# A change to a kernel

A Trainium2 kernel in Tile. Each change is traced through the code before it is run; then its result is given, and at the end why.

## The inputs

From the reference program:

~~~python
D_MODEL = 1024
BATCH = 1
SEQ = 1024
DEPTH = 1
EPS = 1e-6
CHUNK = 128
GM_GROUPS = 8
GM_GROUP_DIM = 64
GM_WIDTH = GM_GROUPS * GM_GROUP_DIM
WINDOW = 128
Q_HEADS = 8
KV_HEADS = 2
Q_PER_KV = Q_HEADS // KV_HEADS
HEAD_DIM = 64
ATTN_WIDTH = Q_HEADS * HEAD_DIM
KV_WIDTH = KV_HEADS * HEAD_DIM
REL_BUCKETS = 32
REL_MAX_EXACT = REL_BUCKETS // 2
REL_MAX_DIST = 128
N_GROUPS_MOE = 4
EXPERTS_PER_GROUP = 4
N_EXPERTS = N_GROUPS_MOE * EXPERTS_PER_GROUP
TOP_K = 2
EXPERT_FF = 512
MASK_VALUE = -1e30
SPLIT_SIZES = (GM_WIDTH, GM_WIDTH, ATTN_WIDTH, KV_WIDTH, KV_WIDTH, D_MODEL, D_MODEL)
SPLIT_POINTS = tuple(int(v) for v in np.cumsum(SPLIT_SIZES)[:-1])
IN_WIDTH = int(sum(SPLIT_SIZES))
kernel_name = "hybrid_gmlp_swa_sink_hiermoe_block"
_drawn_inputs = setup_inputs
def setup_inputs(seed: int = 0) -> dict:
    key = jax.random.key(seed)
    ks = jax.random.split(key, 20)
    f32 = jnp.float32
    nrm = lambda k, shape, scale: jax.random.normal(k, shape, f32) * scale
    L = DEPTH
    return {
        "x": jax.random.normal(ks[0], (BATCH, SEQ, D_MODEL), f32),
        "attn_norm_g": 1.0 + nrm(ks[1], (L, D_MODEL), 0.02),
        "w_in": nrm(ks[2], (L, D_MODEL, IN_WIDTH), D_MODEL ** -0.5),
        "gm_v_norm_g": 1.0 + nrm(ks[3], (L, GM_WIDTH), 0.02),
        "gm_w_spatial": nrm(ks[4], (L, GM_GROUPS, CHUNK, CHUNK), CHUNK ** -0.5),
        "gm_b_spatial": 1.0 + nrm(ks[5], (L, GM_GROUPS, CHUNK), 0.02),
        "attn_sinks": nrm(ks[6], (L, Q_HEADS), 0.5),
        "rel_bias": nrm(ks[7], (REL_BUCKETS, Q_HEADS), 0.5),
        "w_proj_a": nrm(ks[8], (L, GM_WIDTH, D_MODEL), GM_WIDTH ** -0.5),
        "w_proj_b": nrm(ks[9], (L, ATTN_WIDTH, D_MODEL), ATTN_WIDTH ** -0.5),
        "w_out": nrm(ks[10], (L, D_MODEL, D_MODEL), D_MODEL ** -0.5),
        "ffn_norm_g": 1.0 + nrm(ks[11], (L, D_MODEL), 0.02),
        "router_group_w": nrm(ks[12], (L, D_MODEL, N_GROUPS_MOE), D_MODEL ** -0.5),
        "router_group_b": nrm(ks[13], (L, N_GROUPS_MOE), 0.01),
        "router_expert_w": nrm(ks[14], (L, N_GROUPS_MOE, D_MODEL, EXPERTS_PER_GROUP), D_MODEL ** -0.5),
        "router_expert_b": nrm(ks[15], (L, N_GROUPS_MOE, EXPERTS_PER_GROUP), 0.01),
        "expert_w_gate": nrm(ks[16], (L, N_EXPERTS, D_MODEL, EXPERT_FF), D_MODEL ** -0.5),
        "expert_w_up": nrm(ks[17], (L, N_EXPERTS, D_MODEL, EXPERT_FF), D_MODEL ** -0.5),
        "expert_w_down": nrm(ks[18], (L, N_EXPERTS, EXPERT_FF, D_MODEL), EXPERT_FF ** -0.5),
        "final_norm_g": 1.0 + nrm(ks[19], (D_MODEL,), 0.02),
    }
def setup_inputs(seed=0):
    import zlib
    import numpy as np
    out = dict(_drawn_inputs(seed))
    spreads = {}
    factors = {'attn_norm_g': 2.819,
     'gm_v_norm_g': 25.859,
     'gm_b_spatial': 14.624,
     'attn_sinks': 49.842,
     'router_group_b': 42.664,
     'router_expert_b': 64.0,
     'final_norm_g': 8.038,
     'ffn_norm_g': 8.0}
    for name, (base, spread) in spreads.items():
        noise = np.random.default_rng([zlib.crc32(name.encode()), seed]).standard_normal(out[name].shape)
        drawn = base * np.exp(spread * noise) if base else spread * noise
        out[name] = __import__('jax').numpy.asarray(drawn.astype(out[name].dtype))
    for name, factor in factors.items():
        out[name] = (out[name] * factor).astype(out[name].dtype)
    return out
~~~

## The kernel

This version passes the check below. Parts that the changes do not touch are left out, as marked.

~~~python
import math
from contextlib import ExitStack
import concourse.bass as bass
import concourse.tile as tile
from concourse import mybir
from concourse._compat import with_exitstack
from concourse.masks import make_identity
F32 = mybir.dt.float32
F32R = mybir.dt.float32r
BF16 = mybir.dt.bfloat16
I32 = mybir.dt.int32
AF = mybir.ActivationFunctionType
ALU = mybir.AluOpType
AX = mybir.AxisListType
PSUM = bass.MemoryType.PSUM
DRAM = bass.MemoryType.DRAM
P = 128
H = P // 2
S = 1024
D = 1024
KT = D // P
NT = S // P
HT = 4
HS = HT * P
NH = 8
HD = 64
GM = 512
NG = 8
NE = 16
NGRP = 4
FF = 512
FK = FF // P
EPS = 1e-6
NEG = -1e30
CAP = S
XW = D + 8
NOWHERE = 1 << 20
C_U, C_V, C_Q, C_K, C_VV, C_GA, C_GB = 0, 512, 1024, 1536, 1664, 1792, 2816
RSQRT_C2 = (2.0 ** (-26 / 27), 2.0 ** (-8 / 9), 2.0 ** (-2 / 3))
AHEAD = {('k', 1): (3, 4), ('k', 2): (5,), ('f1', 5): (6, 7), ('f1', 7): (8,), ('y', 0): (9, 10), ('y', 1): (11,)}
LATE = (5, 6, 7)
FIRST = 3
ORDER_AT = {("k", 2), ("y", 2)}
AHEAD_0 = {('f1', 5): (0, 1, 2), ('f1', 7): (3, 4, 5), ('y', 0): (6, 7, 8, 9), ('y', 1): (10, 11)}
BESIDE = {
    ("k", 1), ("k", 2), ("k", 3), ("f1", 5), ("f1", 7), ("y", 0), ("y", 1),
}
POOL_LO = (8, 9, 10, 11)
RSQRT_SEED = float(0x5F3759DF) - 2.0**31 - 13 / 27 * 2.0**23
def dram_ap(ap, offset, dims):
    return bass.AP(tensor=ap.tensor, offset=ap.offset + offset, ap=dims)
@with_exitstack
def kernel_body(
    ctx: ExitStack,
    tc: tile.TileContext,
    x: bass.AP,
    attn_norm_g: bass.AP,
    w_in: bass.AP,
    gm_v_norm_g: bass.AP,
    gm_w_spatial: bass.AP,
    gm_b_spatial: bass.AP,
# ... lines 62 to 80 left out
):
# ... lines 82 to 91 left out
    dram = ctx.enter_context(tc.tile_pool(name="dram", bufs=1, space=DRAM))
    xs_d = dram.tile([NE * CAP, XW], F32, name="xs_d")
    h_d = dram.tile([S, D], F32, name="h_d")
    bias_d = dram.tile([NH, 384], F32, name="bias_d")
    const = ctx.enter_context(tc.tile_pool(name="const", bufs=1))
    small = ctx.enter_context(tc.tile_pool(name="small", bufs=2))
    rawp = ctx.enter_context(tc.tile_pool(name="rawp", bufs=3))
    ringp = ctx.enter_context(tc.tile_pool(name="ringp", bufs=5))
    t4 = ctx.enter_context(tc.tile_pool(name="t4", bufs=6))
    slots = ctx.enter_context(tc.tile_pool(name="slots", bufs=12))
    ps = ctx.enter_context(tc.tile_pool(name="ps", bufs=1, space=PSUM))
    def tmp4(shape, dt, name):
        t = t4.tile([P, XW], F32, tag="t4", name=name)
        n = math.prod(shape[1:])
        v = t[0 : shape[0], 0:n]
        if dt != F32:
            v = v.bitcast(dt)
        if len(shape) > 2:
            names = " ".join("abc"[: len(shape) - 1])
            v = v.rearrange(
                f"p ({names}) -> p {names}", **dict(zip("abc", shape[1:]))
            )
        return v
    t2_pool = []
    def tmp2(name):
        return t2_pool[-1].tile([P, 512], F32, tag="t2", bufs=len(t2_pool) + 1, name=name)
    def slot8(shape, dt, name):
        return slots.tile(shape, dt, tag="s8", name=name)
    def ps_mm(name):
        return ps.tile([P, 512], F32, tag="mm", bufs=4, name=name)
    def ps_tp(name):
        return ps.tile([P, 512], F32, tag="tp", bufs=2, name=name)
    def ps_sc(name):
        return ps.tile([P, 512], F32, tag="sc", bufs=2, name=name)
    ident = const.tile([P, P], F32, name="ident")
    make_identity(nc, ident)
    def split_hi_lo(hi, lo, src, scale=None):
        if scale is None:
            nc.scalar.activation(hi, src, AF.Copy)
            nc.vector.tensor_tensor(lo, src, hi, ALU.subtract)
        else:
            nc.scalar.activation(hi, src, AF.Copy, scale=scale)
            nc.vector.scalar_tensor_tensor(lo, src, scale, hi, ALU.mult, ALU.subtract)
    def granule(name, srcs, lo=nc.vector):
        raw = rawp.tile([P, 1024], F32, tag="raw", name=f"raw_{name}")
        for view, src in srcs:
            nc.sync.dma_start(view(raw), src)
        w = ringp.tile([P, 2, 1024], F32R, tag="w", name=f"w_{name}")
        nc.scalar.activation(w[:, 0, :], raw, AF.Copy)
        lo.tensor_tensor(w[:, 1, :], raw, w[:, 0, :], ALU.subtract)
        return w
    def mm3(acc, lhi, llo, rhi, rlo, start, stop):
        nc.tensor.matmul(acc, lhi, rhi, start=start, stop=False)
        nc.tensor.matmul(acc, lhi, rlo, start=False, stop=False)
        nc.tensor.matmul(acc, llo, rhi, start=False, stop=stop)
    def rsqrt_steps(dst, src, n, name):
        y = small.tile([P, n], I32, tag=f"rs_y{n}", name=f"{name}_y")
        yield nc.vector.tensor_scalar(y, src.bitcast(I32), -0.5, RSQRT_SEED, ALU.mult, ALU.add)
        z = y[:].bitcast(F32)
        for i, c2 in enumerate(RSQRT_C2):
            t = small.tile([P, n], F32, tag=f"rs_t{n}", name=f"{name}_t{i}")
# ... lines 153 to 158 left out
            if i < 2:
                nxt = small.tile([P, n], F32, tag=f"rs_n{n}", name=f"{name}_n{i}")[:]
            yield nc.vector.scalar_tensor_tensor(nxt, t, -3.0 * c2, z, ALU.add, ALU.mult)
            z = nxt
    def rsqrt(*args):
        for _ in rsqrt_steps(*args):
            pass
    def rms_rstd(src, junk, name):
        ssq = small.tile([P, 1], F32, tag="ssq", name=f"{name}_ssq")
        nc.scalar.activation(junk, src, AF.Square, accum_out=ssq)
        ms = small.tile([P, 1], F32, tag="ms", name=f"{name}_ms")
        nc.vector.tensor_scalar(ms, ssq, 1.0 / D, EPS, ALU.mult, ALU.add)
        rstd = small.tile([P, 1], F32, tag="rstd", name=f"{name}_rstd")
        rsqrt(rstd[:], ms[:], 1, name)
        return rstd
    first_rows_of = [0, CAP]
    def first_row(p):
        if p == len(first_rows_of):
            first_rows_of.append(
                nc.values_load(
                    base_i[0:1, p : p + 1], engines=[mybir.EngineType.SP],
                    min_val=0, max_val=(NE - 1) * CAP,
                )
            )
        return first_rows_of[p]
    class Granules:
        def __init__(self):
            self.raw = []
            self.split_tiles = []
        def srcs(self, g):
            p, k = divmod(g, 12)
            if k < KT:
                rows = bass.ds(first_row(p) + k * P, P)
                return [(lambda r: r[:, 0:FF], wg[rows, :]), (lambda r: r[:, FF : 2 * FF], wu[rows, :])]
            return [(lambda r: r, wd[bass.ds(first_row(p) // 2 + (k - KT) * P, P), :])]
        def load(self, g):
            if g >= 12 * NE:
                return
            assert g == len(self.raw)
            if g >= 3 and g % 9 in (0, 1):
                raw = moe.tile([P, 1024], F32, tag="raw", name=f"raw_e{g}")[:]
            elif g < 3 or g % 9 in (3, 4, 5):
                raw = rawp.tile([P, 1024], F32, tag="raw", name=f"raw_e{g}")[:]
            else:
                raw = tmp4([P, 1024], F32, f"raw_e{g}")
            for view, src in self.srcs(g):
                nc.sync.dma_start(view(raw), src)
            self.raw.append(raw)
        def take(self, g):
            assert g == len(self.split_tiles)
            if g % 15 in (5, 7, 9, 11, 13):
                w = ringp.tile([P, 2, 1024], F32R, tag="w", name=f"w_e{g}")
            else:
                w = slot8([P, 2, 1024], F32R, f"w_e{g}")
            self.split_tiles.append(w)
        def fill(self, g, pool_lo=(), later=None):
            w, k = self.split_tiles[g], g % 12
            raw, hi, low = self.raw[g], w[:, 0, :], w[:, 1, :]
            if k < KT:
                f = g2T[:, k : k + 1]
                nc.scalar.activation(hi, raw, AF.Copy, scale=f)
                def lo():
                    nc.vector.scalar_tensor_tensor(low, raw, f, hi, ALU.mult, ALU.subtract)
            else:
                nc.scalar.activation(hi, raw, AF.Copy)
                eng = nc.gpsimd if k in pool_lo else nc.vector
                def lo():
                    eng.tensor_tensor(low, raw, hi, ALU.subtract)
            if later is None:
                lo()
            else:
                later.append(lo)
        def split(self, g, *args, **kw):
            if g < 4:
                self.load(g)
            self.take(g)
            self.fill(g, *args, **kw)
            if g >= 12:
                self.load(g + 9)
    granules = Granules()
    region = ExitStack()
    def load_consts():
        nc.scalar.dma_start(sinks, attn_sinks[0].partition_broadcast(P))
        nc.scalar.dma_start(misc, c_misc.partition_broadcast(P))
        nc.scalar.dma_start(
            bsT, gm_b_spatial[0].rearrange("g t -> t g"), allow_slow_non_contiguous=True
        )
        nc.scalar.dma_start(rbias[:, 0:4], router_group_b[0].partition_broadcast(P))
        nc.scalar.dma_start(
            rbias[:, 4:20], router_expert_b[0].rearrange("g e -> (g e)").partition_broadcast(P)
# ... lines 249 to 258 left out
    def setup_consts():
# ... lines 260 to 271 left out
        nc.vector.tensor_scalar(iota_h, iota_p, float(H), None, ALU.add)
        slot = tmp4([P, P], I32, "slot")
        nc.gpsimd.iota(slot, pattern=[[1, P]], base=0, channel_multiplier=0)
        nc.vector.tensor_copy(islot, slot)
    nsinks = const.tile([P, NH], F32, name="nsinks")
    sinks = const.tile([P, NH], F32, name="sinks")
    rbias = const.tile([P, 20], F32, name="rbias")
    bsT = const.tile([P, NG], F32, name="bsT")
    rw = const.tile([P, KT, 20], F32, name="rw")
    misc = const.tile([P, 48], F32, name="misc")
# ... lines 282 to 284 left out
    ones_b = const.tile([P, P], BF16, name="ones_b")
    up_b = const.tile([P, P], BF16, name="up_b")
    g2T = const.tile([P, KT], F32, name="g2T")
    ids = const.tile([P, NT], I32, name="ids")
    islot = const.tile([P, P], BF16, name="islot")
    iotas = const.tile([P, 2], F32, name="iotas")
    iota_p, iota_h = iotas[:, 0:1], iotas[:, 1:2]
    ecum = const.tile([P, NE], BF16, name="ecum")
    cnt_i = const.tile([P, NE], I32, name="cnt_i")
    dup_i = const.tile([P, NE], I32, name="dup_i")
    dup2_i = const.tile([P, NE], I32, name="dup2_i")
    start_i = const.tile([P, NE], I32, name="start_i")
    base_i = const.tile([P, NE], I32, name="base_i")
    own = const.tile([P, NE, 4], F32, name="own")
    moe = None
    with ExitStack() as dctx:
        dense = dctx.enter_context(tc.tile_pool(name="dense", bufs=1))
        t2_pool.append(dense)
        k2 = [dense.tile([P, 5 * P], F32R, name=f"k2{g}") for g in range(2)]
        klo = dense.tile([P, 5 * P], F32R, name="klo")
        vt = dense.tile([P, 5, 2, P], F32R, name="vt")
        bias = dense.tile([P, NH, 2 * P], F32, name="bias")
        def setup_bias():
            rb = small.tile([32, NH], F32, tag="rb", bufs=1, name="rb")
            nc.scalar.dma_start(rb, rel_bias)
            bk = tmp4([32, 384], F32, "bk")
            nc.scalar.dma_start(bk, c_bucket)
            mrow = tmp4([NH, 384], F32, "mrow")
            nc.scalar.dma_start(mrow, c_maskrow.partition_broadcast(NH))
            pb = ps_sc("ps_bias")
# ... lines 315 to 318 left out
            for hh in range(2):
                r = tmp4([P, 4, 2 * P], F32, f"r{hh}")
                nc.scalar.dma_start(
                    r, dram_ap(bias_d[:], hh * 4 * 384, [[1, P], [384, 4], [1, 2 * P]])
# ... lines 323 to 325 left out
        def reverse_bias(rs):
            nc.gpsimd.tensor_scalar(nsinks, sinks, -1.0, None, ALU.mult)
            anti = tmp4([P, P], F32, "anti")
            nc.gpsimd.memset(anti, 0.0)
            nc.gpsimd.affine_select(
# ... lines 331 to 344 left out
        def setup_ws(hf):
            wsT = slot8([P, 2, NG, P], F32R, f"wsT_{hf}")
            for hh in range(2):
                w = tmp4([P, 4, P], F32, f"ws{hh}_{hf}")
                nc.scalar.dma_start(
                    w, gm_w_spatial[0, 4 * hh : 4 * hh + 4].rearrange("g t s -> t g s")
# ... lines 351 to 364 left out
        def load_gB(src, name):
            g = tmp4([P, D], F32, name)
            nc.scalar.dma_start(g, src.partition_broadcast(P))
            return g
        def proj_T(acc, w, xh):
            for k in range(KT):
                mm3(
                    acc, w[:, 0, k, :], w[:, 1, k, :], xh[0][k // 4][:, k % 4, :], xh[1][k // 4][:, k % 4, :],
                    k == 0, k == KT - 1,
                )
        def col_granule(name, c0):
            return granule(
                name,
                [(lambda r: r[:].rearrange("p (k c) -> p k c", c=P),
                  w_in[:, c0 : c0 + P].rearrange("(k p) c -> p k c", p=P))],
            )[:].rearrange("p s (k c) -> p s k c", c=P)
        def row_granule(name, src, c0, i, lo=nc.vector):
            g = granule(
                f"{name}{i}",
                [(lambda r: r[:].rearrange("p (k c) -> p k c", c=512),
                  src[2 * i * P : (2 * i + 2) * P, c0 : c0 + 512].rearrange("(k p) c -> p k c", p=P))],
                lo,
            )
            return g[:].rearrange("p s (k c) -> p s k c", c=512)
        def row_granules(name, src, c0):
            return [row_granule(name, src, c0, i) for i in range(4)]
        def proj_rows(acc, lhi, llo, gs):
            for k in range(KT):
                g = gs[k // 2]
                mm3(acc, lhi(k), llo(k), g[:, 0, k % 2, :], g[:, 1, k % 2, :], k == 0, k == KT - 1)
        def normed_input(hf, got):
            n0 = hf * HT
            xts = {}
            def load(i):
                xts[i] = tmp4([P, D], F32, f"x_{n0 + i}")
                nc.sync.dma_start(xts[i], x[(n0 + i) * P : (n0 + i + 1) * P, :])
            load(0)
            gB1 = load_gB(attn_norm_g[0], f"gB1_{hf}")
            xh = [
# ... lines 404 to 406 left out
            for i in range(HT):
                n = n0 + i
                xn = tmp4([P, D], F32, f"xn_{n}")
                rstd = rms_rstd(xts[i], xn, f"n1_{n}")
                nc.vector.scalar_tensor_tensor(xn, xts[i], rstd, gB1, ALU.mult, ALU.mult)
                if i + 1 < HT:
                    load(i + 1)
                yield
                for q in range(2):
# ... lines 416 to 424 left out
                yield
            gmg = got["gmg"] = tmp4([P, GM], F32, f"gmg_{hf}")
            nc.scalar.dma_start(gmg, gm_v_norm_g[0].partition_broadcast(P))
        def first_input():
# ... lines 429 to 440 left out
        def second_input():
            got = {}
            for _ in normed_input(1, got):
                pass
            return got["xh"], got["gmg"], None
        def half(hf, xh, gmg, gs):
# ... lines 447 to 451 left out
            for i in range(HT):
# ... lines 453 to 462 left out
                st = small.tile([P, 6], F32, tag="bst", name=f"bst_{hf}_{i}")
                nc.vector.bn_stats(st, gv)
                mv = small.tile([P, 2], F32, tag="mv", name=f"mv_{hf}_{i}")
                nc.vector.bn_aggr(mv, st)
                ve = small.tile([P, 1], F32, tag="ve", name=f"ve_{hf}_{i}")
                nc.vector.tensor_scalar(ve, mv[:, 1:2], EPS, None, ALU.add)
                rs = small.tile([P, 1], F32, tag="lnrs", name=f"lnrs_{hf}_{i}")
# ... lines 470 to 555 left out
            def attn_probs(i, g):
# ... lines 557 to 561 left out
                gp = halves[g]
                sc = tmp4([P, 4, 2 * P], F32, f"sc_{n}_{g}")
                nm = small.tile([P, 4], F32, tag="nm", name=f"nm_{n}_{g}")
                den = small.tile([P, 4], F32, tag="den", name=f"den_{n}_{g}")
# ... lines 566 to 583 left out
                es = small.tile([P, 4], F32, tag="es", name=f"es_{n}_{g}")
# ... lines 585 to 587 left out
                rden = small.tile([P, 4], F32, tag="rden", name=f"rden_{n}_{g}")
# ... lines 589 to 594 left out
            def attn_values(i, g, sc):
# ... lines 596 to 599 left out
                for kb in range(nk):
                    pt = ps_tp(f"ps_pt_{n}_{g}_{kb}")
                    for c in range(4):
                        nc.tensor.transpose(
                            pt[:, c * P : (c + 1) * P], sc[:, c, kb * P : (kb + 1) * P], ident
                        )
                    pT = tmp4([P, 2, 512], F32R, f"pT_{n}_{g}_{kb}")
                    split_hi_lo(pT[:, 0, :], pT[:, 1, :], pt)
                    vb = i + kb + (2 - nk)
                    for part in range(2):
                        nc.tensor.matmul(
                            pv, vt[:, vb, g, :], pT[:, part, :],
                            start=kb + part == 0, stop=kb == nk - 1 and part == 1,
                        )
                b = tmp4([P, 4, P], F32, f"b_{n}_{g}")[gp]
                pv = pv[:].rearrange("p (c t) -> p c t", t=P)
                nc.scalar.activation(b, pv[other], AF.Copy)
                nc.vector.tensor_tensor(b, pv[gp], b, ALU.add)
                split_hi_lo(bT[0][gp, :, tiles[i]], bT[1][gp, :, tiles[i]], b)
            def gate(br, j, c_gate):
                w = col_granule(f"g{br}{j}_{hf}", c_gate + j * P)
                acc = ps_mm(f"ps_g{br}{j}_{hf}")
                proj_T(acc, w, xh)
                th = tmp2(f"th{br}{j}_{hf}")
                return th, nc.scalar.activation(th, acc, AF.Tanh, scale=0.5)
            def proj(br, j, wp, srcT):
                acc = ps_mm(f"ps_p{br}{j}_{hf}")
                pc = slice((j % 2) * P, (j % 2 + 1) * P)
                for k in range(4):
                    mm3(
                        acc, wp[:, 0, k, pc], wp[:, 1, k, pc], srcT[0][:, k, :], srcT[1][:, k, :],
                        k == 0, k == 3,
                    )
                return acc
            def wp_granule(br, j):
                cs = slice(j * P, (j + 2) * P)
                if br == "a":
                    srcs = [(lambda r: r[:].rearrange("p (k c) -> p k c", c=2 * P),
                             w_proj_a[:, cs].rearrange("(k p) c -> p k c", p=P))]
                else:
                    srcs = [
                        (lambda r, g=g: r[g * HD : (g + 1) * HD, :].rearrange("p (k c) -> p k c", c=2 * P),
                         w_proj_b[g * 256 : (g + 1) * 256, cs].rearrange("(k p) c -> p k c", p=HD))
                        for g in range(2)
                    ]
                return granule(f"p{br}{j}_{hf}", srcs)[:].rearrange("p s (k c) -> p s k c", c=2 * P)
# ... lines 646 to 675 left out
            if hf == 1:
                nonlocal moe
                dctx.close()
                moe = ctx.enter_context(tc.tile_pool(name="moe", bufs=2))
                t2_pool.append(moe)
            hs = [slot8([P, 2, D], F32, f"h{i}_{hf}") for i in range(2)]
            for i in range(HT):
                nc.sync.dma_start(hs[i // 2][:, i % 2, :], x[(t0 + i) * P : (t0 + i + 1) * P, :])
            xh_next = None
            ssq = small.tile([P, 2, HT], F32, tag="ssq4", name=f"ssq4_{hf}")
            lg = small.tile([P, 2, HT, 20], F32, tag="lg", bufs=1, name=f"lg_{hf}")
            for nh in range(2):
                gs = row_granules(f"wo{nh}_{hf}_", w_out, nh * 512)
                for i in range(HT):
                    acc = ps_mm(f"ps_o_{hf}_{nh}_{i}")
                    proj_rows(
                        acc, lambda k: ms[k // 4][0][:, k % 4, tiles[i]],
                        lambda k: ms[k // 4][1][:, k % 4, tiles[i]], gs,
                    )
                    h = hs[i // 2][:, i % 2, nh * 512 : (nh + 1) * 512]
                    nc.vector.tensor_tensor(h, acc, h, ALU.add)
                    last = hf == 1 and nh == 1
                    if last and i < 2:
                        granules.split(2 * i)
                        granules.split(2 * i + 1)
                    if last and i == 1:
                        for g in range(4, 12):
                            granules.load(g)
                    if last and i == HT - 1:
                        region.enter_context(
                            tc.manual_schedule(
                                engines={mybir.EngineType.DVE, mybir.EngineType.Activation}
                            )
                        )
                    pl = logits(t0 + i, nh, h, ssq[:, nh, i : i + 1])
                    routed = {i: i for i in range(HT)} if hf == 1 else {1: 0, 3: 2}
                    if nh == 0 or i not in routed:
                        nc.vector.tensor_copy(lg[:, nh, i, :], pl)
                    else:
# ... lines 715 to 718 left out
                        )
                        if last and i == HT - 2:
                            while next(steps) != t0 + first:
                                pass
                            waiting = steps
                        else:
                            both = [waiting, steps] if last and i == HT - 1 else [steps]
                            for _ in take_turns(*both):
                                pass
                if hf == 0 and nh == 0:
                    xh_next = second_input()
            return xh_next
        def logits(n, nh, h, ssq):
# ... lines 732 to 734 left out
            for k in range(4):
                nc.tensor.transpose(pt[:, k * P : (k + 1) * P], h[:, k * P : (k + 1) * P], ident)
            hT = tmp2(f"hT_{n}_{nh}")
            nc.scalar.activation(hT, pt, AF.Copy)
            pl = ps_sc(f"ps_l_{n}_{nh}")
            for k in range(4):
                nc.tensor.matmul(
                    pl[:, 0:20], hT[:, k * P : (k + 1) * P], rw[:, 4 * nh + k, :],
                    start=(k == 0), stop=(k == 3),
                )
            return pl[:, 0:20]
        def small_tile(shape, tag, n):
            return small.tile([P, *shape], F32, tag=tag, name=f"{tag}_{n}")
        def take_turns(*chains):
            chains = list(chains)
            while chains:
                for c in list(chains):
                    if next(c, chains) is chains:
                        chains.remove(c)
                    else:
                        yield
        def first_max(mx, oh, vals, name):
            full = list(oh.shape)
            tag = "g" if name[0] == "g" else "e"
            wide = (slice(None),) * (len(full) - 1) + (None,)
            t = small.tile(full, F32, tag=f"ft_{tag}", name=f"ft_{name}")
            r = small.tile(full[:-1], F32, tag=f"fr_{tag}", name=f"fr_{name}")
            d = desc4[(slice(None),) + (None,) * (len(full) - 2) + (slice(None),)].to_broadcast(full)
            yield nc.vector.tensor_reduce(mx, vals, AX.X, ALU.max)
            yield nc.vector.tensor_tensor(t, vals, mx[wide].to_broadcast(full), ALU.is_ge)
            yield nc.vector.tensor_tensor(t, t, d, ALU.mult)
            yield nc.vector.tensor_reduce(r, t, AX.X, ALU.max)
            yield nc.vector.tensor_tensor(oh, t, r[wide].to_broadcast(full), ALU.is_equal)
        def place(i, hl, oh):
            if i == 0:
                xlate.extend(ps_mm(f"ps_late_{nh}") for nh in range(2))
            for nh in range(2):
                cs = slice(nh * 512, (nh + 1) * 512)
                for j in range(2):
                    nc.tensor.matmul(
                        xlate[nh], oh, hl[:, j, cs], start=(i + j == 0), stop=(i + j == len(LATE))
                    )
        def route(n, hs, ssq, lg, pl):
            T = len(hs)
# ... lines 779 to 785 left out
            if n == LATE[-1]:
                for i, parts in enumerate(late):
                    place(i, *parts)
            rows = []
            for i, h in enumerate(hs):
                row, r = tmp4([P, XW], F32, f"row_{n + i}"), rstd[:, i : i + 1]
                rows.append(row)
                if n + i in LATE:
# ... lines 794 to 796 left out
                if n + i in LATE:
                    oh = small.tile([P, P], F32R, tag="place", name=f"place_{n}")
# ... lines 799 to 802 left out
                nc.gpsimd.tensor_copy(row[:, D + 4 : D + 5].bitcast(I32), ids[:, n + i : n + i + 1])
                nc.gpsimd.memset(row[:, D + 5 : XW], 0.0)
            l = small_tile([T, 20], "l", n)
            el, gl = small_tile([4 * T, 4], "el", n), small_tile([T, 4], "gl", n)
# ... lines 807 to 825 left out
            eb = small.tile([P, T, NE], BF16, tag="eb", name=f"eb_{n}")
# ... lines 827 to 834 left out
            def expert_onehot(j, oh):
                nc.vector.tensor_tensor(
                    eoh[:, j].rearrange("p t (g e) -> p (t g) e", e=4), oh,
                    gohw[:, :, None].to_broadcast([P, 4 * T, 4]), ALU.mult,
                )
# ... lines 840 to 878 left out
            si = small.tile([P, 2, T], I32, tag="si", name=f"si_{n}")
            def places():
# ... lines 881 to 888 left out
                if n == LATE[-1]:
                    place(len(late) - 1, *late[-1])
                for j in range(2):
                    yield nc.vector.tensor_tensor(sp[:, j], eoh[:, j], rk, ALU.mult)
# ... lines 893 to 924 left out
        def clear_queues(j):
            if j == 0:
                zero = tmp4([P, XW], F32, "zero")
                nc.gpsimd.memset(zero, 0.0)
                nc.gpsimd.memset(zero[:, D + 4 : D + 5].bitcast(I32), NOWHERE)
                zeros.append(zero)
            for e in (2 * j, 2 * j + 1):
                nc.scalar.dma_start(xs_d[e * CAP : e * CAP + P, :], zeros[0])
# ... lines 933 to 938 left out
        one = small.tile([P, 1], F32, tag="one", bufs=1, name="one")
# ... lines 940 to 949 left out
    def order_experts():
        def square_tile(name):
            t = tmp2(name)
            return t[:, 0 : NE * NE].rearrange("p (a b) -> p a b", b=NE)
        def row_tile(shape, tag, n):
            return small.tile([P, *shape], F32, tag=tag, name=f"{tag}_{n}")
        def inner(v):
            return v[:, None, :].to_broadcast([P, NE, NE])
        def outer(v):
            return v[:, :, None].to_broadcast([P, NE, NE])
        key = row_tile([NE], "rk", "key")
        nc.vector.scalar_tensor_tensor(key, cnt, float(NE * CAP), ebase, ALU.mult, ALU.subtract)
        for e in range(2):
            nc.vector.memset(key[:, e : e + 1], float((4 - e) * S * NE * CAP))
        big = square_tile("big")
        nc.vector.tensor_tensor(big, inner(key), outer(key), ALU.is_gt)
        rank = row_tile([NE], "el", "rank")
        nc.vector.tensor_reduce(rank, big, AX.X, ALU.add)
        at = square_tile("at")
        nc.vector.tensor_tensor(at, inner(rank), outer(rank_at), ALU.is_equal)
        base = row_tile([NE], "cw", "base")
        nc.vector.tensor_tensor(big, at, inner(ebase), ALU.mult)
        nc.vector.tensor_reduce(base, big, AX.X, ALU.add)
        nc.vector.tensor_copy(base_i, base)
        yield
        nc.vector.tensor_tensor(big, at, inner(cnt), ALU.mult)
        nc.vector.tensor_reduce(cnt, big, AX.X, ALU.add)
        nc.vector.tensor_copy(cnt_i[:, 2:NE], cnt[:, 2:NE])
        nc.vector.tensor_reduce(
            own[:, 2:NE], at[:, 2:NE].rearrange("p a (g e) -> p a e g", e=4), AX.X, ALU.add
        )
        place_tables(slice(2, NE), base)
        yield
    def place_tables(ps, base):
        n = ps.stop - ps.start
        cn = cnt[:, ps]
        st = small.tile([P, n], F32, tag="el2", name=f"st_{n}")
        nc.vector.tensor_scalar(st, cn, float(-P), 0.0, ALU.add, ALU.max)
        nc.vector.tensor_tensor(start_i[:, ps], st, base[:, ps], ALU.add)
        dup = small.tile([P, n], F32, tag="oh1", name=f"dup_{n}")
        nc.vector.tensor_scalar(dup, cn, float(P - 1), None, ALU.add)
        up = small.tile([P, n], I32, tag="oh2", name=f"up_{n}")
# ... lines 992 to 994 left out
        for rows, to in ((iota_p, dup_i), (iota_h, dup2_i)):
            far = small.tile([P, n], F32, tag="oh2", name=f"far_{n}")
            nc.vector.tensor_scalar(far, dup, rows, float(NOWHERE), ALU.is_gt, ALU.mult)
            nc.vector.tensor_copy(to[:, ps], far)
    def load_x(src, name, tag="t4", **kw):
        if tag == "t4":
            xt = tmp4([P, XW], F32, f"xt_{name}")
        elif tag == "s8":
            xt = slot8([P, 2 * D], F32, f"xt_{name}")[:, 0:XW]
        else:
            xt = moe.tile([P, XW], F32, tag=tag, bufs=1, name=f"xt_{name}")
        nc.sync.dma_start(xt, src, **kw)
        return xt
    def transpose_x(xt, name, first=4, meta_src=None, xT=None):
        if xT is None:
            xT = slot8([P, 2, KT, P], F32R, f"xT_{name}")
        meta = moe.tile([P, 8], F32, tag="meta", bufs=4, name=f"meta_{name}")
        if meta_src is None:
            nc.gpsimd.tensor_copy(meta, xt[:, D:XW])
        else:
            nc.sync.dma_start(meta, meta_src)
        pts = []
        for q in range(2):
            pt = ps_tp(f"ps_xT_{name}_{q}")
            for k in range(4):
                nc.tensor.transpose(
                    pt[:, k * P : (k + 1) * P], xt[:, (4 * q + k) * P : (4 * q + k + 1) * P], ident
                )
            pts.append(pt[:].rearrange("p (k t) -> p k t", t=P))
        pieces = [(0, first), (first, 4), (4, 8)] if first < 4 else [(0, 4), (4, 8)]
        for k0, k1 in pieces:
            split_hi_lo(
                xT[:, 0, k0:k1, :], xT[:, 1, k0:k1, :], pts[k0 // 4][:, k0 % 4 : k0 % 4 + k1 - k0, :]
            )
        return xT, meta
    def gate_up_of(xT, e, accs):
        gu = [
            g[:].rearrange("p s (m f) -> p s m f", f=FF)
            for g in granules.split_tiles[12 * e : 12 * e + KT]
        ]
        def gate_up(f, k):
            fs = slice(f * 256, (f + 1) * 256)
            mm3(
                accs[f], xT[:, 0, k, :], xT[:, 1, k, :], gu[k][:, 0, :, fs], gu[k][:, 1, :, fs],
                k == 0, k == KT - 1,
            )
        return gate_up
    def expert_tile(
        xT, meta, e, dup, name, at=None, keep=False, bank=ps_mm, bank_T=ps_sc, accs=None, done=0
    ):
        at = at or (lambda step: None)
        dn = granules.split_tiles[12 * e + KT : 12 * e + 12]
        hT = moe.tile([P, 2, FK, P], F32R, tag="hT", bufs=1, name=f"hT_{name}")
        accs = accs or [bank(f"ps_gu_{name}_{f}") for f in range(2)]
        gate_up = gate_up_of(xT, e, accs)
        def hidden(f):
            hid = moe.tile([P, 256], F32, tag="hid", name=f"hid_{name}_{f}")
            nc.scalar.activation(hid, accs[f][:, 0:256], AF.Silu)
            nc.vector.tensor_tensor(hid, hid, accs[f][:, 256:512], ALU.mult)
            return hid
        def hidden_T(f, hid):
            pt = bank_T(f"ps_hT_{name}_{f}")
            for k in range(2):
                nc.tensor.transpose(pt[:, k * P : (k + 1) * P], hid[:, k * P : (k + 1) * P], ident)
            ks = slice(2 * f, 2 * f + 2)
            split_hi_lo(
                hT[:, 0, ks, :], hT[:, 1, ks, :], pt[:, 0 : 2 * P].rearrange("p (k t) -> p k t", t=P)
            )
        for k in range(4):
# ... lines 1064 to 1073 left out
        gate_up(1, 5)
        at(("f1", 5))
        hidden_T(0, hid0)
        gate_up(1, 6)
        gate_up(1, 7)
        hid1 = hidden(1)
        cw, parts = moe.tile([P, 1], F32, tag="cw", name=f"cw_{name}"), small.tile([P, 4], F32, tag="es")
# ... lines 1081 to 1083 left out
        )
        at(("f1", 7))
        ys = [bank(f"ps_y_{name}_{nh}") for nh in range(2)]
        def down(k):
            order = [(nh, i) for nh in range(2) for i in range(3)]
            if k == 0:
                order.sort(key=lambda o: o[1] == 2)
            for nh, i in order:
                a, b = ((0, 0), (0, 1), (1, 0))[i]
                nc.tensor.matmul(
                    ys[nh], hT[:, a, k, :], dn[k][:, b, nh * 512 : (nh + 1) * 512],
                    start=k + i == 0, stop=k == FK - 1 and i == 2,
                )
        down(0)
# ... lines 1098 to 1107 left out
        yt = moe.tile([P, XW], F32, tag="yt", bufs=1, name=f"yt_{name}")[:, 0:D]
        nc.scalar.activation(yt[:, 0:512], ys[0], AF.Copy, scale=cw)
        nc.vector.tensor_scalar(yt[:, 512:D], ys[1], cw, None, ALU.mult)
        if dup is not None:
            idx_t = moe.tile([P, 1], I32, tag="idx", name=f"idx_{name}")
            nc.gpsimd.tensor_tensor(idx_t, idx, dup, ALU.add)
            idx = idx_t[:]
        nc.gpsimd.indirect_dma_start(
            out=h_d[:], out_offset=bass.IndirectOffsetOnAxis(ap=idx, axis=0),
            in_=yt, in_offset=None, bounds_check=S - 1, oob_is_err=False, compute_op=ALU.add,
        )
    def first_rows(e):
        return load_x(xs_d[bass.ds(first_row(e), P), :], f"{e}")
    def last_rows(e):
        n = nc.values_load(cnt_i[0:1, e : e + 1], min_val=0, max_val=S)
        start = nc.values_load(
            start_i[0:1, e : e + 1], engines=[mybir.EngineType.SP],
            min_val=0, max_val=NE * CAP - P,
        )
        meta = moe.tile([P, 8], F32, tag="meta2", bufs=1, name=f"meta2_{e}")
        for part in (slice(0, H), slice(H, P)):
            nc.sync.dma_start(meta[part], xs_d[bass.ds(start + H, H), D:XW], cond=n > P)
        return n, load_x(xs_d[bass.ds(start, P), :], f"{e}l", cond=n > P), meta
    def half_tile(xt, xT, meta, e, name, fill):
# ... lines 1132 to 1143 left out
        cw = moe.tile([P, 1], F32, tag="cw", name=f"cw_{name}")
        parts = small.tile([P, 4], F32, tag="es", name=f"own_{name}")
# ... lines 1146 to 1149 left out
        idx = moe.tile([P, 1], I32, tag="idx", name=f"idx_{name}")
        nc.gpsimd.tensor_tensor(idx, meta[:, 4:5].bitcast(I32), dup2_i[:, e : e + 1], ALU.add)
        hT = moe.tile([P, 2, FK, P], F32R, tag="hT", bufs=1, name=f"hT_{name}")[:, 0]
        accs = [ps_sc(f"ps_gu_{name}_{f}") for f in range(2)]
        def gate_up(f, k):
            for b in range(2):
                nc.tensor.matmul(
                    accs[f], xT[:, k, :], gu[k][:, b, :, f * 256 : (f + 1) * 256],
                    start=k + b == 0, stop=k == KT - 1 and b == 1,
                )
        def hidden(f):
            low = tmp2(f"low_{name}_{f}")[hi]
            nc.scalar.activation(low, accs[f][lo], AF.Copy)
            hid = moe.tile([P, 256], F32, tag="hid", name=f"hid_{name}_{f}")[hi]
            nc.vector.tensor_tensor(hid, accs[f][hi, 0:256], low[:, 0:256], ALU.add)
            nc.scalar.activation(hid, hid, AF.Silu)
            nc.vector.tensor_tensor(low[:, 256:512], accs[f][hi, 256:512], low[:, 256:512], ALU.add)
            nc.vector.tensor_tensor(hid, hid, low[:, 256:512], ALU.mult)
            return hid
        def hidden_T(f, hid):
            pt = ps_tp(f"ps_hT_{name}_{f}")[:, 0:P]
            for k in range(2):
                nc.tensor.transpose(
                    pt[:, k * H : (k + 1) * H], hid[:, k * P : (k + 1) * P], ident[hi, hi]
                )
            ks = slice(2 * f, 2 * f + 2)
            split_hi_lo(hT[:, ks, hi], hT[:, ks, lo], pt.rearrange("p (k t) -> p k t", t=H))
        def down(k):
            for nh in range(2):
                for b in range(2):
                    nc.tensor.matmul(
                        ys[nh], hT[:, k, :], dn[k][:, b, nh * 512 : (nh + 1) * 512],
                        start=k + b == 0, stop=k == FK - 1 and b == 1,
                    )
        for k in range(KT):
# ... lines 1185 to 1197 left out
        yt = moe.tile([P, XW], F32, tag="yt", bufs=1, name=f"yt_{name}")[hi, 0:D]
        for nh in range(2):
            cs = slice(nh * 512, (nh + 1) * 512)
            low = tmp2(f"ylow_{name}_{nh}")[hi]
            nc.scalar.activation(low, ys[nh][lo], AF.Copy, scale=cw[lo])
            nc.vector.scalar_tensor_tensor(yt[:, cs], ys[nh][hi], cw[hi], low, ALU.mult, ALU.add)
        nc.gpsimd.indirect_dma_start(
            out=h_d[:], out_offset=bass.IndirectOffsetOnAxis(ap=idx[hi], axis=0),
            in_=yt, in_offset=None, bounds_check=S - 1, oob_is_err=False, compute_op=ALU.add,
        )
    def more_tiles(e, n, xlast, mlast, fill, first):
# ... lines 1209 to 1214 left out
        def last_tile(name):
            with tc.If((n - 1) % P < H) as few:
                half_tile(xlast, xT, mlast, e, f"{name}h", fill)
            with few.Else():
                xl, ml = transpose_x(xlast, f"{name}l", 4, None, xT)
                fill(0)
                def beside(step):
                    if step == ("f1", 7):
                        fill(1)
                expert_tile(xl, ml, e, dup_i[:, e : e + 1], f"{name}l", beside, **banks)
        with tc.If(n > P) as more:
            with tc.If(n <= 2 * P) as two:
                last_tile(f"{e}")
            with two.Else():
                with tc.For_i(1, (n - 1) // P, 1) as j:
# ... lines 1230 to 1233 left out
                    xm, mm = transpose_x(
                        load_x(xs_d[bass.ds(startm, P), :], f"{e}m", "yt"), f"{e}m", xT=xT
                    )
                    expert_tile(xm, mm, e, None, f"{e}m", **banks)
                last_tile(f"{e}n")
        with more.Else():
            fill(0)
            fill(1)
    region.enter_context(
        tc.manual_schedule(
            engines={mybir.EngineType.PE, mybir.EngineType.SP, mybir.EngineType.Pool}
        )
    )
    lows = []
    for g in range(4, 8):
        granules.split(g, later=lows)
    lows.pop(0)()
    for g in range(12, 15):
        granules.load(g)
    xT, meta = transpose_x(xearly[0], "0", 4, xs_d[0:P, D:XW])
    for lo in lows:
        lo()
    place_tables(slice(0, 2), ebase)
    xnext = first_rows(1)
    for g in range(15, 21):
        granules.load(g)
    n, *lasts = last_rows(0)
    for g in range(8, 12):
        granules.split(g, POOL_LO)
    ordering = order_experts()
    for e in range(NE - 1):
        accs = [ps_mm(f"ps_gu_{e}_{f}") for f in range(2)]
        gate_up = gate_up_of(xT, e, accs)
        first = range(12 * e + 12, 12 * e + 12 + (FIRST if e else 0))
        def fill(k):
            gate_up(0, k)
            gate_up(1, k)
            if k == 0:
                for g in first:
                    granules.fill(g)
        more_tiles(e, n, *lasts, fill, first)
        for g in first:
            granules.load(g + 9)
        got = {}
        def ahead(step):
            if e == 0 and step in ORDER_AT:
                next(ordering)
            if step == ("k", 0):
                got["n"] = last_rows(e + 1)
            if step == ("f1", 7):
                got["x"] = transpose_x(xnext, f"{e + 1}")
            for j in (AHEAD if e else AHEAD_0).get(step, ()):
                if 12 * (e + 1) + j < 12 * NE:
                    granules.split(12 * (e + 1) + j, POOL_LO if e + 2 < NE else ())
            if step == ("y", 0) and e + 2 < NE:
                got["next"] = first_rows(e + 2)
        expert_tile(xT, meta, e, None, f"{e}", ahead, accs=accs, done=2)
        n, *lasts = got["n"]
        xT, meta = got["x"]
        xnext = got.get("next")
    e = NE - 1
    fj = slot8([P, 2, D], F32, "fj")
    fgB, junk = fj[:, 0, :], fj[:, 1, :]
    nc.sync.dma_start(fgB, final_norm_g.partition_broadcast(P))
    def token_rows(meta, dup, name, tag="raw"):
        idx = meta[:, 4:5].bitcast(I32)
        if dup is not None:
            idx_t = moe.tile([P, 1], I32, tag="idx", name=f"idx_{name}")
# ... lines 1302 to 1305 left out
        else:
            hr = moe.tile([P, D], F32, tag=tag, name=f"hr_{name}")[:]
# ... lines 1308 to 1314 left out
    def rstd_steps(rstd, ssq, n, name):
        yield nc.vector.tensor_scalar(ssq, ssq, 1.0 / D, EPS, ALU.mult, ALU.add)
        yield from rsqrt_steps(rstd[:], ssq[:], n, f"n3_{name}")
    def final_rstd(ssq, n, name):
        rstd = small.tile([P, n], F32, tag="rstdf", name=f"rstdf_{name}")
        for _ in rstd_steps(rstd, ssq, n, name):
            pass
        return rstd
    def final_scale(row, rstd, g):
        nc.vector.scalar_tensor_tensor(row, row, rstd, g, ALU.mult, ALU.mult)
    def add_rows(ys, cw, rows, name):
        ssq = small.tile([P, 2], F32, tag="nm", name=f"ssqf_{name}")
        for nh in range(2):
            cs = slice(nh * 512, (nh + 1) * 512)
            nc.vector.scalar_tensor_tensor(rows[:, cs], ys[nh], cw, rows[:, cs], ALU.mult, ALU.add)
            nc.scalar.activation(junk[:, cs], rows[:, cs], AF.Square, accum_out=ssq[:, nh : nh + 1])
        return ssq
    puts = []
    def put(rows, idx):
        p = nc.gpsimd.indirect_dma_start(
            out=out, out_offset=bass.IndirectOffsetOnAxis(ap=idx, axis=0),
            in_=rows, in_offset=None, bounds_check=S - 1, oob_is_err=False,
        )
        for before in puts:
            tc.declare_no_dep(p.ins, before.ins, reason="an expert has a token once")
        puts.append(p)
    def finish(rows, ssq, idx, name, also=()):
        lo, hi = slice(0, 512), slice(512, D)
        nc.gpsimd.tensor_tensor(rows[:, hi], rows[:, hi], fgB[:, hi], ALU.mult)
        for other in also:
            put(*other)
        nc.vector.tensor_tensor(ssq[:, 0:1], ssq[:, 0:1], ssq[:, 1:2], ALU.add)
        rstd = final_rstd(ssq[:, 0:1], 1, name)
        final_scale(rows[:, lo], rstd, fgB[:, lo])
        nc.scalar.activation(rows[:, hi], rows[:, hi], AF.Copy, scale=rstd)
        put(rows, idx)
    rows, idx = token_rows(meta, None, f"{e}")
    hb = []
    for m in range(NT):
        if m < 3:
            h = rawp.tile([P, 1024], F32, tag="raw", name=f"hb_{m}")[:]
        else:
            h = tmp4([P, D], F32, f"hb_{m}")
        nc.sync.dma_start(h, h_d[m * P : (m + 1) * P, :])
        hb.append(h)
    ssqs = [small.tile([P, 5 - g], F32, tag="ssq4", name=f"ssqf_{g}") for g in range(2)]
    def squares(m):
        nc.scalar.activation(junk, hb[m], AF.Square, accum_out=ssqs[m // 4][:, m % 4 : m % 4 + 1])
    def all_rows(ys, cw, rows, name):
        rstd = []
        def scale(m):
            row, r = (rows, rstd[0][:, 4:5]) if m is None else (hb[m], rstd[m // 4][:, m % 4 : m % 4 + 1])
            if m in (1, 3, 7, None):
                nc.scalar.activation(row, row, AF.Copy, scale=r)
                nc.gpsimd.tensor_tensor(row, row, fgB, ALU.mult)
            else:
                final_scale(row, r, fgB)
            if m is not None:
                nc.sync.dma_start(out[m * P : (m + 1) * P, :], row)
# ... lines 1374 to 1386 left out
        rstd.append(small.tile([P, 4], F32, tag="rstdf", name=f"rstdf_{name}1"))
# ... lines 1388 to 1403 left out
    def early_squares(step):
        if step == ("y", 1):
            squares(0)
            squares(1)
        elif step == ("y", 2):
            squares(2)
            squares(3)
# ... lines 1411 to 1417 left out
        def beside(step):
            if step in BESIDE:
                next(pieces)
# ... lines 1421 to 1455 left out
_INS = ['x', 'attn_norm_g', 'w_in', 'gm_v_norm_g', 'gm_w_spatial', 'gm_b_spatial', 'attn_sinks',
# ... lines 1457 to 1459 left out
_CONSTS = ['c_bucket', 'c_maskrow', 'c_misc']
_OUTS = [((1, 1024, 1024), 'float32')]
def kernel(**inputs):
# ... lines 1463 to 1470 left out
    for name in _INS + _CONSTS:
        a = _np.ascontiguousarray(inputs[name] if name in inputs else consts[name])
        arrays[f"in_{name}_dram"] = a
        args.append(nc.dram_tensor(f"in_{name}_dram", a.shape, _mybir.dt.from_np(a.dtype), kind="ExternalInput").ap())
    for i, (shape, dtype) in enumerate(_OUTS):
        dt = _mybir.dt.from_np(_np.dtype(dtype))
        args.append(nc.dram_tensor(f"out_{i}_dram", shape, dt, kind="ExternalOutput").ap())
# ... lines 1478 to 1483 left out
~~~

## The check

Each version is built for the chip and then run in the instruction-level simulator with its race detector on. The run must end, and the outputs must be finite and agree with the reference within bounds. A version can fail by a data race, a semaphore race, a deadlock, NaN or inf, wrong values, a read of memory that it has not written, or a refusal by the build. The simulator fills memory that was never written with NaN and refuses most reads of bytes that still belong to an earlier tile. Tile gives a tile its slot at its first write; tiles of one tag take their slots in the order in which the code first writes them, while other ready work may be reordered; a deadlock over slots is found when the kernel is built. The race detector takes semaphore waits and drains, with what follows from them, as order. Queue order serves between TensorE's matmuls and transposes, except in the row-tile case below; on another engine it does not order a compute instruction's write after an earlier compute instruction's read, whatever the distance. It also counts as data races, when nothing orders them, two engines on one PSUM bank and 32-partition quadrant, reads included; two matmuls from different row tiles of one tiling mode into one bank and quadrant; and two Pool instructions in which different Q7 cores both read or both write the same 16 partitions, the cores being counted from each operand's start partition. A wait on an engine's compute instruction covers its earlier compute instructions. Most reads of SBUF or PSUM bytes last written under another tensor's name are refused, padding included.

## Change 1, to the kernel above

~~~diff
--- before.py
+++ after.py
@@ -41,11 +41,15 @@
 LATE = (5, 6, 7)
 FIRST = 3
 ORDER_AT = {("k", 2), ("y", 2)}
-AHEAD_0 = {('f1', 5): (0, 1, 2), ('f1', 7): (3, 4, 5), ('y', 0): (6, 7, 8, 9), ('y', 1): (10, 11)}
+AHEAD_0 = {('f1', 5): (2,), ('f1', 7): (3, 4, 5), ('y', 0): (6, 7, 8, 9), ('y', 1): (10, 11)}
 BESIDE = {
     ("k", 1), ("k", 2), ("k", 3), ("f1", 5), ("f1", 7), ("y", 0), ("y", 1),
 }
 POOL_LO = (8, 9, 10, 11)
+RAW_AT = {
+    **{g: "rawp" for g in (0, 1, 2, 14, 15)}, **{g: "t4" for g in (16, 17, 18)},
+    **{g: "moe" for g in (19, 20)}, 11: "yt", 13: "hT",
+}
 RSQRT_SEED = float(0x5F3759DF) - 2.0**31 - 13 / 27 * 2.0**23
 def dram_ap(ap, offset, dims):
     return bass.AP(tensor=ap.tensor, offset=ap.offset + offset, ap=dims)
@@ -195,12 +199,17 @@
             if g >= 12 * NE:
                 return
             assert g == len(self.raw)
-            if g >= 3 and g % 9 in (0, 1):
+            place = RAW_AT.get(g) or ("rawp", "t4", "moe")[(g // 3 + 2) % 3 if g % 9 != 2 else 1]
+            if place == "rawp":
+                raw = rawp.tile([P, 1024], F32, tag="raw", name=f"raw_e{g}")[:]
+            elif place == "t4":
+                raw = tmp4([P, 1024], F32, f"raw_e{g}")
+            elif place == "moe":
                 raw = moe.tile([P, 1024], F32, tag="raw", name=f"raw_e{g}")[:]
-            elif g < 3 or g % 9 in (3, 4, 5):
-                raw = rawp.tile([P, 1024], F32, tag="raw", name=f"raw_e{g}")[:]
+            elif place == "yt":
+                raw = moe.tile([P, XW], F32, tag="yt", bufs=1, name=f"raw_e{g}")[:, 0:1024]
             else:
-                raw = tmp4([P, 1024], F32, f"raw_e{g}")
+                raw = moe.tile([P, 1024], F32, tag="hT", bufs=1, name=f"raw_e{g}")[:]
             for view, src in self.srcs(g):
                 nc.sync.dma_start(view(raw), src)
             self.raw.append(raw)
@@ -233,7 +242,9 @@
                 self.load(g)
             self.take(g)
             self.fill(g, *args, **kw)
-            if g >= 12:
+            if 14 <= g <= 20:
+                self.load(g + 8)
+            if g == 12 or g >= 20:
                 self.load(g + 9)
     granules = Granules()
     region = ExitStack()
@@ -699,7 +710,7 @@
                         granules.split(2 * i)
                         granules.split(2 * i + 1)
                     if last and i == 1:
-                        for g in range(4, 12):
+                        for g in range(4, 14):
                             granules.load(g)
                     if last and i == HT - 1:
                         region.enter_context(
@@ -1248,7 +1259,7 @@
     for g in range(4, 8):
         granules.split(g, later=lows)
     lows.pop(0)()
-    for g in range(12, 15):
+    for g in range(14, 15):
         granules.load(g)
     xT, meta = transpose_x(xearly[0], "0", 4, xs_d[0:P, D:XW])
     for lo in lows:
@@ -1258,7 +1269,7 @@
     for g in range(15, 21):
         granules.load(g)
     n, *lasts = last_rows(0)
-    for g in range(8, 12):
+    for g in range(8, 14):
         granules.split(g, POOL_LO)
     ordering = order_experts()
     for e in range(NE - 1):
~~~

### Trace

1. The diff, hunk by hunk.
- `AHEAD_0` at `('f1', 5)` shrinks from offsets 0, 1, 2 to offset 2, so granules 12 and 13 leave that step.
- `RAW_AT` is new. It names a staging pool for 0-2, 11, 13 and 14-20.
- `load` picks among tags `raw` (rawp, 3 slots), `t4` (6), moe `raw` (2), moe `yt` (1) and moe `hT` (1).
- `split` loads g+8 for 14..20 and g+9 for 12 and for g >= 20.
- The loads at `i == 1` now run 4..13, the later loop only 14, and the splits before the expert loop 8..13.

2. Do the asserts hold? `assert g == len(self.raw)` sees 0..3 from the splits, then 4..13, 14 and 15..20, so the length is 21. `split(12)` loads 21 and `split(13)` loads none. `split(14)` loads 22, 15 loads 23, 16 loads 24, 19 loads 27. `split(20)` takes both branches and loads 28, then 29. 21 loads 30, 22 loads 31, 23 loads 32. For e=1, `first` is 24..26 and its loop loads 33..35; `split(27)` then loads 36. Near the end the `first` loop of e=14 loads 189..191, and `split(183)` asks for 192, which returns. In `take` the order is 8..13, then 14 at f1/5, 15..17, 18..21, 22..23. No index is skipped or repeated.

3. Which pool does each granule get? The formula gives 3-5 rawp, 6-8 t4, 9-10 moe, 12 rawp (`(4+2)%3` is 0). From 21 on: 21-23 rawp, 24-26 t4, 27-28 moe, 29 t4, 30 rawp. The old rule gave residues 3-5 rawp, 0-1 moe and the rest t4, which is the same map for g >= 21. Only 11..20 differ.

4. rawp, three slots, order 0..5, 12, 14, 15, 21, 22, 23. Granule 12 needs raw 3, whose `split` is written at `i == 1` before the loads. Granule 14 needs raw 4: both readers are issued before it, the high part in `split(4, later=lows)` and the low part by `lows.pop(0)()`. Granule 15 needs raw 5, and its load stands after `for lo in lows`. Granule 21 follows the fill of 12, 22 that of 14, and 23 that of 15. No load waits for a reader that itself waits behind that load.

5. t4, six slots. The early loads now hold 6, 7, 8 where 11 was also there, so the routing rows have one slot more. Before the expert loop the writers are xt_1, 16, 17, 18 and xt_0l. With 6 and 7 freed by `lows`, the live set is 8, xt_1, 16, 17, 18, xt_0l, which is six. During expert 0, xt_0l is freed by `more_tiles` and xt_1l arrives at ("k", 0), giving five. Loads 24, 25, 26 come after the fills of 16, 17, 18. At load 29 the live set is xt_1l, 24, 25, 26, plus 29, and xt_2 makes six. It fits.

6. moe `raw`, two slots: 9, 10, then 19, 20. The SP queue stops at load 19 until `split(9)`, and at 20 until `split(10)`. Could those splits need anything behind the loads on SP? They read raw 8..13, traced earlier, and `g2T`. `last_rows(0)` has `values_load(cnt_i...)` before them on the other engines, but those read `cnt_i` in SBUF and not a product of SP's later DMAs. The conditional loads are first consumed in `more_tiles`. No cycle. 27 follows the fill of 19 and 28 that of 20.

7. moe `yt`, one slot. Raw 11 is [P, XW] with the view `[:, 0:1024]`; each wd DMA row is 1024 wide, so all bytes read are written. Its readers are the ACT copy and the Pool subtract in `split(11, POOL_LO)` (k = 11). The next printed `yt` tiles are in `more_tiles` and `expert_tile`, later in code. Whether the left-out lines that fill `xearly` use this tag cannot be told; `load_x` has an "s8" branch that no printed call uses.

8. moe `hT`, one slot. Raw 13 is [P, 1024] F32, 4096 bytes per partition; the real hT is [P, 2, 4, 128] F32R, also 4096. `srcs(13)` has k = 1, so wg fills columns 0:512 and wu 512:1024: every byte is written under this name. Both fill readers (ACT, then DVE since k < KT) precede expert 0's first `hT`. The tag does not grow.

9. Split destinations. Granule 12 is `s8`, 13 is ring (13 is in the tuple). Ring: 5, 7, 9, 11, 13 fill five slots once the w_out granules have been read. The next ring tile is 20 (20 % 15 = 5), at ("y", 0), after the `gate_up` calls that read 5 and 7. `s8`: 0, 1, 2, 3, 4, 6, 8, 10 are eight, xT_0 nine, 12 ten, and probably a further xT in the partly hidden `more_tiles` eleven, against twelve. Then 14 comes at f1/5: eight + xT_0 + 12 + 14 = eleven once that xT is dead. xT_1 and 15 onward follow at f1/7, after the last gate/up reads of expert 0.

10. Does an early load need a register not yet computed? Granules 12..23 use `first_row(1)`, which is the constant CAP. Granule 24 is the first with p = 2, reading `base_i`. It is loaded in `split(16)` at f1/7, after `next(ordering)` at ("k", 2) wrote `base_i`. So load 21 before the loop is harmless.

11. Operands. No new instruction form appears. The Pool subtract reads SBUF only, no PSUM tile changes, and fills 12 and 13 use `g2T`, already needed by granule 0. The Trainium skill's "DMA: Bandwidth & Descriptors" says that only the full semaphore count means landed data; Tile's own waits cover raw 11 and 13 as for every other raw tile, and reuse of their slots waits on both readers.

12. Weighing. Load order, pool occupancy, register timing and initialisation all close. The riskiest new accesses are raw 11 in the single `yt` slot and raw 13 in the single `hT` slot; `for g in range(8, 14): granules.split(g, POOL_LO)` reads both before the expert loop writes the tags again. What remains is an unseen earlier user of those tags, which would show as a slot deadlock. The forecast is a pass.

Verdict before the run: it passes the check (chance of passing: 86 in 100).

### Result

The version passed the check.

## Why change 1 passed

A near version deadlocked:

~~~text
DeadlockException: Deadlock detected!
Tile hT_0h_6000 (needed by I-5953, BassTileConditionalBlock from kernel.py::1234) is waiting for a slot of tag 'hT' of pool 'moe' (bufs=1); all of that tag's slots are held by raw_e13_5391.
If the tiles on a line above must be live at the same time, raise bufs= for their tag or give some of them another tag.
  line 1487, in kernel: with _tile.TileContext(nc) as tc:
~~~

From that version to this one:

~~~diff
--- before.py
+++ after.py
@@ -42,5 +42,5 @@
 FIRST = 3
 ORDER_AT = {("k", 2), ("y", 2)}
-AHEAD_0 = {('f1', 5): (0, 1, 2), ('f1', 7): (3, 4, 5), ('y', 0): (6, 7, 8, 9), ('y', 1): (10, 11)}
+AHEAD_0 = {('f1', 5): (2,), ('f1', 7): (3, 4, 5), ('y', 0): (6, 7, 8, 9), ('y', 1): (10, 11)}
 BESIDE = {
     ("k", 1), ("k", 2), ("k", 3), ("f1", 5), ("f1", 7), ("y", 0), ("y", 1),
@@ -243,5 +243,7 @@
             self.take(g)
             self.fill(g, *args, **kw)
-            if g >= 12:
+            if 14 <= g <= 20:
+                self.load(g + 8)
+            if g == 12 or g >= 20:
                 self.load(g + 9)
     granules = Granules()
@@ -1268,5 +1270,5 @@
         granules.load(g)
     n, *lasts = last_rows(0)
-    for g in range(8, 12):
+    for g in range(8, 14):
         granules.split(g, POOL_LO)
     ordering = order_experts()
~~~

The easiest place to break is raw 13 in tag `hT`, which has `bufs=1`. Its slot frees only after both readers in `fill(13)`, the ACT copy and the DVE subtraction.

Here `for g in range(8, 14): granules.split(g, POOL_LO)` issues both before the expert loop. The next `hT` tile is written inside `more_tiles`, so it waits only for work that stands ahead of it.

In the near version `range(8, 12)` stopped short. Granule 13 was offset 1 of `('f1', 5): (0, 1, 2)`, so `split(13)` ran inside `expert_tile` of expert 0. `more_tiles(e, n, *lasts, fill, first)` is written before that, and its `half_tile(xlast, xT, mlast, e, f"{name}h", fill)` makes `hT_0h`. DVE and Activation are under `tc.manual_schedule`, so the fill cannot be hoisted over the conditional block. The block waited for the slot and the slot's readers stood behind the block. The message names this pair: `hT_0h_6000` waiting and `raw_e13_5391` holding.

The deciding rule comes from the code and the message: with one slot and a fixed engine order, every reader of the holder must be issued before the next tile of the tag is first written, where that write, or the conditional block that holds it, stands in the reader's own fixed engine order. The near version gives no program, so nothing reaches a chip.

The trace in hindsight. The forecast was right. Step 8 decided it, with step 12 quoting the loop that places both readers of raw 13 ahead of expert 0's first `hT`. Step 3 is loose: "Only 11..20 differ" holds as a range, but by recount only 11, 13, 15, 18 and 20 change pool; 12, 14, 16, 17 and 19 keep theirs. The other recounted numbers agree with the code. Step 7 rested on hidden lines for `xearly`, and step 9 on a guess that `more_tiles` takes a further `xT`. The pass settles, for the build and simulator, that no earlier user of `yt` or `hT` blocks the early loads and that twelve `s8` slots suffice.

To carry over. When a load is staged early in a borrowed single-slot tag, find that tag's next writer, conditional blocks included, and check that every reader of the staged tile is issued before it on engines whose order is fixed.
